# A change to a kernel

A Trainium2 kernel in Tile for eight cores. Each change is traced through the code before it is run; then its result is given, and at the end why.

## The inputs

From the reference program:

~~~python
D_MODEL = 2048
BATCH = 1
SEQ = 256
DEPTH = 2
N_MIXERS = 2
N_S5 = (DEPTH + 1) // 2
N_CONV = DEPTH // 2
S5_GROUP = 16
S5_GROUPS = D_MODEL // S5_GROUP
S5_STATE = 64
S5_CHUNK = 128
DT_MIN = 1e-3
DT_MAX = 1e-1
CONV_WIDTH = 31
D_FF = ((8 * D_MODEL + 3 * 256 - 1) // (3 * 256)) * 256
ALPHA = (2 * DEPTH) ** 0.25
BETA = (8 * DEPTH) ** -0.25
LN_EPS = 1e-5
N_MOD = 6
kernel_name = 'hybrid_s5_conformer_conv_deepnorm_adaln'
_drawn_inputs = setup_float32
def setup_float32(seed: int = 0) -> dict:
    key = jax.random.key(0)
    ks = jax.random.split(key, 24)
    f32 = jnp.float32
    D, G, P, I, F, W = D_MODEL, S5_GROUPS, S5_STATE, S5_GROUP, D_FF, CONV_WIDTH
    nrm = lambda k, shape, s: jax.random.normal(k, shape, f32) * s
    n_idx = jnp.arange(P, dtype=f32)
    return {
        'x': nrm(ks[0], (BATCH, SEQ, D), 1.0),
        'c': nrm(ks[1], (BATCH, D), 1.0),
        'ada_w': nrm(ks[2], (DEPTH, D, N_MOD * D), 0.1 * D ** -0.5),
        'ada_b': nrm(ks[3], (DEPTH, N_MOD * D), 0.01),
        'ln_g': 1.0 + nrm(ks[4], (DEPTH, 2, D), 0.01),
        'ln_b': nrm(ks[5], (DEPTH, 2, D), 0.01),
        's5_lam_re': -0.5 + nrm(ks[6], (N_S5, G, P), 0.01),
        's5_lam_im': math.pi * n_idx + nrm(ks[7], (N_S5, G, P), 0.01),
        's5_log_dt': jax.random.uniform(ks[8], (N_S5, G), f32, math.log(DT_MIN), math.log(DT_MAX)),
        's5_b_re': nrm(ks[9], (N_S5, G, P, I), (2 * I) ** -0.5),
        's5_b_im': nrm(ks[10], (N_S5, G, P, I), (2 * I) ** -0.5),
        's5_c_re': nrm(ks[11], (N_S5, G, I, P), (2 * P) ** -0.5),
        's5_c_im': nrm(ks[12], (N_S5, G, I, P), (2 * P) ** -0.5),
        's5_d': nrm(ks[13], (N_S5, D), 1.0),
        's5_w_glu': nrm(ks[14], (N_S5, D, 2 * D), BETA * D ** -0.5),
        'cv_w_pw1': nrm(ks[15], (N_CONV, D, 2 * D), D ** -0.5),
        'cv_w_dw': nrm(ks[16], (N_CONV, W, D), W ** -0.5),
        'cv_b_dw': nrm(ks[17], (N_CONV, D), 0.01),
        'cv_norm_g': 1.0 + nrm(ks[18], (N_CONV, D), 0.01),
        'cv_norm_b': nrm(ks[19], (N_CONV, D), 0.01),
        'cv_w_pw2': nrm(ks[20], (N_CONV, D, D), BETA * D ** -0.5),
        'ffn_w_gu': nrm(ks[21], (DEPTH, D, 2 * F), D ** -0.5),
        'ffn_w_down': nrm(ks[22], (DEPTH, F, D), BETA * F ** -0.5),
    }
def setup_float32(seed=0):
    import zlib
    import numpy as np
    out = dict(_drawn_inputs(seed))
    spreads = {}
    factors = {'ada_b': 6.92,
     'ln_g': 2.769,
     'ln_b': 2.701,
     's5_lam_re': 64.0,
     's5_lam_im': 64.0,
     's5_log_dt': 64.0,
     's5_b_re': 64.0,
     's5_b_im': 64.0,
     's5_c_re': 64.0,
     's5_c_im': 64.0,
     'cv_b_dw': 8.0,
     'cv_norm_g': 64.0,
     'cv_norm_b': 64.0}
    for name, (base, spread) in spreads.items():
        noise = np.random.default_rng([zlib.crc32(name.encode()), seed]).standard_normal(out[name].shape)
        drawn = base * np.exp(spread * noise) if base else spread * noise
        out[name] = __import__('jax').numpy.asarray(drawn.astype(out[name].dtype))
    for name, factor in factors.items():
        out[name] = (out[name] * factor).astype(out[name].dtype)
    return out
def setup_inputs():
    return {k: jnp.asarray(v).astype(jnp.bfloat16) for k, v in setup_float32(0).items()}
~~~

## The kernel

This version passes the check below. Parts that the changes do not touch are left out, as marked.

~~~python
import math
from concourse import bass, mybir
BF = mybir.dt.bfloat16
F32 = mybir.dt.float32
I32 = mybir.dt.int32
I16 = mybir.dt.int16
ALU = mybir.AluOpType
ACTF = mybir.ActivationFunctionType
AX = mybir.AxisListType
GROUPS = [list(range(8))]
CORES = ("core_a", "core_b", "hbm")
D = 2048
# ... lines 13 to 15 left out
W = 31
# ... lines 17 to 36 left out
def kernel(tc, ins, outs):
    from contextlib import ExitStack
    with ExitStack() as es:
        _kernel(tc, ins, outs, es)
def _kernel(tc, ins, outs, es):
    nc = tc.nc
    V, S, G, PE, SP = nc.vector, nc.scalar, nc.gpsimd, nc.tensor, nc.sync
    sync_dep = mybir.DependencyInfo(mybir.DependencyClass.Sync, mybir.DependencyReason.DATA)
    cpool = es.enter_context(tc.sbuf_pool(name="const", bufs=1))
    spool = es.enter_context(tc.sbuf_pool(name="scr", bufs=1))
    wpool = es.enter_context(tc.sbuf_pool(name="wts", bufs=1))
    psum = es.enter_context(tc.psum_pool(name="ps", bufs=1))
    def ct(shape, dt, name):
        return cpool.tile(shape, dt, name=name, tag=name)
    def st(shape, dt, tag, bufs=2):
        return spool.tile(shape, dt, name=tag, tag=tag, bufs=bufs)
    def mmps(shape=(128, 512), dt=F32):
        return psum.tile(list(shape), dt, name="mm", tag="mm", bufs=6)
    def auxps(shape=(128, 512), dt=F32):
        return psum.tile(list(shape), dt, name="aux", tag="aux", bufs=2)
    pid = SP.partition_id()
    identf = ct([128, 128], F32, "identf")
    G.memset(identf[:], 0.0)
    G.affine_select(out=identf[:], in_=identf[:], compare_op=ALU.not_equal, fill=1.0, base=0, pattern=[[-1, 128]], channel_multiplier=1)
    ident = ct([128, 128], BF, "ident")
    V.tensor_copy(ident[:], identf[:])
    NK = 41
    kvi = ct([128, NK], F32, "kvi")
    G.iota(kvi[:, 0:9], [[1, 9]], base=0, channel_multiplier=0, allow_small_or_imprecise_dtypes=True)
    G.iota(kvi[:, 9:41], [[8, 32]], base=0, channel_multiplier=0, allow_small_or_imprecise_dtypes=True)
    vrow = ct([128, 128], BF, "vrow")
# ... lines 68 to 85 stand in the diff
    lamrow = ct([8, 2, 128], BF, "lamrow")
    S.dma_start(out=lamrow[:, 0, :], in_=ins["s5_lam_re"][0].rearrange("(a e) p -> a (e p)", e=2))
    S.dma_start(out=lamrow[:, 1, :], in_=ins["s5_lam_im"][0].rearrange("(a e) p -> a (e p)", e=2))
    dtrow = ct([8, 2], BF, "dtrow")
    S.dma_start(out=dtrow[:], in_=ins["s5_log_dt"][0].rearrange("(a e) -> a e", e=2))
    braw = ct([128, 2, 8, 16], BF, "braw")
    S.dma_start(out=braw[:, 0], in_=ins["s5_b_re"][0].rearrange("(a e) p i -> (e p) a i", e=2))
    S.dma_start(out=braw[:, 1], in_=ins["s5_b_im"][0].rearrange("(a e) p i -> (e p) a i", e=2))
    craw = ct([128, 2, 2, 2, 64], BF, "craw")
    for ri, nm in enumerate(("s5_c_re", "s5_c_im")):
        src = ins[nm][0].rearrange("(h g) o p -> (g o) h p", h=2)
        S.dma_start(out=craw[:, ri, :, 0, :], in_=src)
    xtok = ct([128, 2, 256], BF, "xtok")
    S.dma_start(out=xtok[:], in_=ins["x"][0].rearrange("(b p) n -> p b n", p=128))
    OFF = {}
    o = 24
    for nm, n in (("s5_d", 2), ("ln_g", 8), ("ln_b", 8), ("cv_b_dw", 2), ("cv_w_dw", 62), ("cv_norm_g", 2), ("cv_norm_b", 2)):
        OFF[nm] = o
        o += n
    def load_vrow():
        own = bass.ds(pid * 256, 256)
        SP.dma_start(out=vrow[0:24, :], in_=ins["ada_b"].rearrange("l (m n) -> (l m) n", m=6)[:, own].rearrange("a (j n) -> a j n", n=128))
        G.dma_start(out=vrow[24:26, :], in_=ins["s5_d"].rearrange("l (j n) -> (l j) n", n=128))
        for nm in ("ln_g", "ln_b"):
            SP.dma_start(out=vrow[OFF[nm] : OFF[nm] + 8, :], in_=ins[nm].rearrange("l t n -> (l t) n")[:, own].rearrange("a (j n) -> a j n", n=128))
# ... lines 111 to 118 stand in the diff
        for q in range(2):
            t = slot()[:, 0:2048].rearrange("p (k n) -> p k n", k=8)
            for e in range(2):
                wload(t[:, 4 * e : 4 * e + 4], src[:, 8 * q + 4 * e : 8 * q + 4 * e + 4, :])
            ts.append(t)
        return lambda k, c: ts[k // 8][:, k % 8, 128 * c : 128 * c + 128]
    def load_ada(l, m):
        return load_mat(ins["ada_w"][l, :, bass.ds(pid * 256 + m * 2048, 256)])
    def load_cols(w, off):
        return load_mat(w[:, bass.ds(pid * 256 + off, 256)])
    def load_gu(l):
        ts = []
        for q in range(8):
            t = slot()[:, 0:2816].rearrange("p (k n) -> p k n", k=2)
            for gv in range(2):
                src = ins["ffn_w_gu"][l, 256 * q : 256 * q + 256, bass.ds(pid * FL + gv * FF, FL)]
                wload(t[:, :, gv * FL : gv * FL + FL], src.rearrange("(k p) n -> p k n", p=128))
            ts.append(t)
        return ts
    def load_down(l):
        ts = []
        for q in range(4):
            t = slot()
# ... lines 142 to 147 stand in the diff
    w_sc = load_ada(0, 1)
    load_vrow()
    nrow = ct([32, 128], BF, "nrow")
    for i, nm in enumerate(("cv_norm_g", "cv_norm_b")):
        G.dma_start(out=nrow[16 * i : 16 * i + 16, :], in_=ins[nm][0].rearrange("(k n) -> k n", n=128))
    w_sh = load_ada(0, 0)
    w_gt = load_ada(0, 2)
    ps = auxps()
    PE.matmul(ps[:, 0:16], lhsT=crow[:], rhs=ident[0:16, 0:16], start=True, stop=True)
    cth = ct([128, 16], F32, "cth")
    S.activation(cth[:], ps[:, 0:16], ACTF.Tanh, scale=0.5)
    ch = ct([128, 16], F32, "ch")
    V.tensor_scalar(out=ch[:], in0=ps[:, 0:16], scalar1=0.5, scalar2=None, op0=ALU.mult)
    cact = ct([128, 16], BF, "cact")
    V.scalar_tensor_tensor(out=cact[:], in0=cth[:], scalar=1.0, in1=ch[:], op0=ALU.add, op1=ALU.mult)
    ldt = ct([8, 2, 64], BF, "ldt")
    V.tensor_copy(ldt[:], dtrow[:].unsqueeze(2).broadcast_to([8, 2, 64]))
    ps = auxps()
    PE.matmul(ps[:, 0:8], lhsT=lamrow[:, 0, :], rhs=ident[0:8, 0:8], start=True, stop=True)
    PE.matmul(ps[:, 8:16], lhsT=lamrow[:, 1, :], rhs=ident[0:8, 0:8], start=True, stop=True)
    PE.matmul(ps[:, 16:24], lhsT=ldt[:].rearrange("a e p -> a (e p)"), rhs=ident[0:8, 0:8], start=True, stop=True)
# ... lines 169 to 171 left out
    S.activation(dt[:], ps[:, 16:24], ACTF.Exp)
    lrt = ct([128, 2, 8], F32, "lrt")
    V.tensor_tensor(out=lrt[:], in0=lam[:], in1=dt[:].unsqueeze(1).broadcast_to([128, 2, 8]), op=ALU.mult)
# ... lines 175 to 178 left out
    CW2 = 2 * math.pi - CW1
    PI_ = 3.1415925
    def tables_a(a, b):
# ... lines 182 to 184 left out
        V.tensor_tensor(out=angr[:, k], in0=lrt[:, 0, :].unsqueeze(1).broadcast_to(sh_), in1=kb, op=ALU.mult)
        S.activation(Emag[:, k], angr[:, k], ACTF.Exp)
        V.tensor_tensor(out=ang[:, k], in0=lrt[:, 1, :].unsqueeze(1).broadcast_to(sh_), in1=kb, op=ALU.mult)
        V.tensor_scalar(out=nr[:, k], in0=ang[:, k], scalar1=1.0 / (2 * math.pi), scalar2=MAGIC, op0=ALU.mult, op1=ALU.add)
        V.tensor_scalar(out=nr[:, k], in0=nr[:, k], scalar1=MAGIC, scalar2=None, op0=ALU.subtract)
        V.scalar_tensor_tensor(out=ang[:, k], in0=nr[:, k], scalar=-CW1, in1=ang[:, k], op0=ALU.mult, op1=ALU.add)
        V.scalar_tensor_tensor(out=ang[:, k], in0=nr[:, k], scalar=-CW2, in1=ang[:, k], op0=ALU.mult, op1=ALU.add)
        V.tensor_scalar(out=ang[:, k], in0=ang[:, k], scalar1=PI_, scalar2=-PI_, op0=ALU.min, op1=ALU.max)
    def tables_b(a, b):
        k = slice(a, b)
        S.activation(sn[:, k], ang[:, k], ACTF.Sin)
        S.activation(cs[:, k], ang[:, k], ACTF.Sin, scale=0.5)
        S.activation(cs[:, k], cs[:, k], ACTF.Square)
        V.tensor_scalar(out=cs[:, k], in0=cs[:, k], scalar1=-2.0, scalar2=1.0, op0=ALU.mult, op1=ALU.add)
# ... lines 199 to 201 left out
    V.tensor_tensor(out=pw[:, 0], in0=Emag[:, 0:9, :], in1=cs[:, 0:9, :], op=ALU.mult)
    V.tensor_tensor(out=pw[:, 1], in0=Emag[:, 0:9, :], in1=sn[:, 0:9, :], op=ALU.mult)
    pwx = st([128, 2, 9, 8, 16], BF, "gz1", 1)
    S.copy(pwx[:, 0], pw[:, 0].unsqueeze(3).broadcast_to([128, 9, 8, 16]))
    G.tensor_copy(pwx[:, 1], pw[:, 1].unsqueeze(3).broadcast_to([128, 9, 8, 16]))
    den = ct([128, 2, 8], F32, "den")
    V.tensor_tensor(out=den[:], in0=lam[:], in1=lam[:], op=ALU.mult)
    rden = ct([128, 8], F32, "rden")
    V.tensor_tensor(out=rden[:], in0=den[:, 0], in1=den[:, 1], op=ALU.add)
    V.reciprocal(rden[:], rden[:])
    rl = ct([128, 2, 8], F32, "rl")
    V.tensor_tensor(out=rl[:], in0=lam[:], in1=rden[:].unsqueeze(1).broadcast_to([128, 2, 8]), op=ALU.mult)
    am1 = ct([128, 8], F32, "am1")
    V.tensor_scalar(out=am1[:], in0=pw[:, 0, 1, :], scalar1=1.0, scalar2=None, op0=ALU.subtract)
# ... lines 216 to 218 left out
    V.tensor_tensor(out=cf[:, 0], in0=am1[:], in1=rl[:, 0], op=ALU.mult)
    V.tensor_tensor(out=tcf[:, 0], in0=ai1, in1=rl[:, 1], op=ALU.mult)
    V.tensor_tensor(out=cf[:, 1], in0=ai1, in1=rl[:, 0], op=ALU.mult)
    V.tensor_tensor(out=tcf[:, 1], in0=am1[:], in1=rl[:, 1], op=ALU.mult)
    V.tensor_tensor(out=cf[:, 0], in0=cf[:, 0], in1=tcf[:, 0], op=ALU.add)
    V.tensor_tensor(out=cf[:, 1], in0=cf[:, 1], in1=tcf[:, 1], op=ALU.subtract)
# ... lines 225 to 229 left out
    V.tensor_tensor(out=tB[0][:], in0=braw[:, 0], in1=cr_, op=ALU.mult)
    V.tensor_tensor(out=tB[1][:], in0=braw[:, 1], in1=ci_, op=ALU.mult)
    V.tensor_tensor(out=tB[2][:], in0=braw[:, 1], in1=cr_, op=ALU.mult)
    V.tensor_tensor(out=tB[3][:], in0=braw[:, 0], in1=ci_, op=ALU.mult)
    V.tensor_tensor(out=Bb[:, 0], in0=tB[0][:], in1=tB[1][:], op=ALU.subtract)
    V.tensor_tensor(out=Bb[:, 1], in0=tB[2][:], in1=tB[3][:], op=ALU.add)
    sZ = [128, 8, 8, 16]
    def pbc(ri, k0):
# ... lines 238 to 251 stand in the diff
    ps = auxps((128, 2, 2, 128), BF)
    for ri in range(2):
        for h in range(2):
            PE.transpose(ps[:, ri, h, :], craw[:, ri, h].rearrange("p d q -> p (d q)"), ident[:])
    for ri in range(2):
        for e in range(2):
            pp = slice(64 * e, 64 * e + 64)
            src = ps[pp, ri].rearrange("p h (a e o) -> p (h a) e o", a=4, e=2)[:, :, e, :]
            V.tensor_copy(Cc[pp, ri], src)
            V.tensor_scalar(out=Cp[pp, ri, :, e], in0=src, scalar1=1.0 - 2.0 * ri, scalar2=None, op0=ALU.mult)
    ps = auxps()
    PE.matmul(ps[:, 0:128], lhsT=vrow[:], rhs=ident[:], start=True, stop=True)
    vec = ct([128, 128], F32, "vec")
    S.copy(vec[:], ps[:, 0:128])
    ps = auxps()
    PE.matmul(ps[:, 0:32], lhsT=nrow[:], rhs=ident[0:32, 0:32], start=True, stop=True)
    cvn = ct([128, 2, 16], F32, "cvn")
    V.tensor_copy(cvn[:], ps[:, 0:32].rearrange("p (a k) -> p a k", a=2))
    def vcol(nm, idx=0):
        return vec[:, OFF[nm] + 2 * idx : OFF[nm] + 2 * idx + 2]
    mods = [ct([128, 6, 2], F32, f"mod{l}") for l in range(2)]
    def gemv(l, m, w):
        ps = auxps()
        for j in range(2):
            for k in range(16):
                PE.matmul(ps[:, j : j + 1], lhsT=w(k, j), rhs=cact[:, k : k + 1], start=(k == 0), stop=(k == 15))
        V.tensor_tensor(out=mods[l][:, m, :], in0=ps[:, 0:2], in1=vec[:, 12 * l + 2 * m : 12 * l + 2 * m + 2], op=ALU.add)
        return mods[l][:, m, :]
    def plus1(t, name, scale=1.0):
        r = ct([128, 2], F32, name)
        V.tensor_scalar(out=r[:], in0=t, scalar1=1.0, scalar2=scale, op0=ALU.add, op1=ALU.mult)
        return r
    def gb(l, which, sc1, sh, name):
        g = ct([128, 2], F32, name + "g")
        b = ct([128, 2], F32, name + "b")
        V.tensor_tensor(out=g[:], in0=vcol("ln_g", 2 * l + which), in1=sc1[:], op=ALU.mult)
        V.tensor_tensor(out=b[:], in0=vcol("ln_b", 2 * l + which), in1=sc1[:], op=ALU.mult)
        V.tensor_tensor(out=b[:], in0=b[:], in1=sh, op=ALU.add)
        return g, b
    H = 128
    FM = 264
# ... lines 293 to 304 stand in the diff
        sq = st([128, 2, H], F32, "sq")
        S.activation(sq[:], z, ACTF.Square)
        return sq
    def stats_mm(z, sq, dst):
# ... lines 309 to 335 stand in the diff
        dg = st([128, 2, H], F32, "dg")
        V.tensor_scalar(out=dg[:, 0, :], in0=identf[:], scalar1=y[:], scalar2=None, op0=ALU.mult)
        V.tensor_scalar(out=dg[:, 1, :], in0=identf[:], scalar1=nm[:], scalar2=None, op0=ALU.mult)
        ps = auxps()
        PE.matmul(ps[:, 0:256], lhsT=onesf[:], rhs=dg[:].rearrange("p a t -> p (a t)"), start=True, stop=True)
        ab = st([128, 2, H], dt_, "ab" if dt_ == F32 else "abb", 2)
        S.copy(ab[:], ps[:, 0:256].rearrange("p (a t) -> p a t", a=2))
        return ab
    def new_msg(gp, bp, hf):
        msg = st([128, FM], I16, "msg")
        if hf == 0:
            m = msg[:, 0:260].bitcast(BF).rearrange("p (j n) -> p j n", j=2)
            V.tensor_copy(m[:, :, 128], gp[:])
            V.tensor_copy(m[:, :, 129], bp[:])
        else:
            V.memset(msg[:, 0:260].rearrange("p (j n) -> p j n", j=2)[:, :, 128:130], 0)
        return msg
    def fill_msg(msg, z, gp):
        for j in range(2):
            V.tensor_scalar(out=msg[:, 130 * j : 130 * j + 128].bitcast(BF), in0=z[:, j, :], scalar1=gp[:, j : j + 1], scalar2=None, op0=ALU.mult)
    def mstat(t):
        return t[..., 260:264].bitcast(F32)
    def zk(zall, hf, k):
        r, j = divmod(k, 2)
        n = 130 if hf == 0 else 128
        return zall[:, r, 130 * j : 130 * j + n].bitcast(BF)
    def ztiles():
        return [st([128, 8, FM], I16, f"gz{h}", 1) for h in range(2)]
    def ytiles():
        return [st([128, 8, 256], BF, f"gy{h}", 1) for h in range(2)]
# ... lines 366 to 368 left out
        V.tensor_scalar(out=g[:], in0=vcol("ln_g", 2 * l + which), scalar1=ALPHA, scalar2=None, op0=ALU.mult)
        V.tensor_scalar(out=b[:], in0=vcol("ln_b", 2 * l + which), scalar1=ALPHA, scalar2=None, op0=ALU.mult)
        return g, b
    def ln_own(z, ab, g, b):
        sh_ = [128, 2, H]
        t = st(sh_, F32, "lnt")
        ax = st(sh_, F32, "ax")
        V.tensor_tensor(out=t[:], in0=z[:], in1=ab[:, 0, :].unsqueeze(1).broadcast_to(sh_), op=ALU.mult)
        V.tensor_tensor(out=t[:], in0=t[:], in1=ab[:, 1, :].unsqueeze(1).broadcast_to(sh_), op=ALU.add)
        for j in range(2):
            S.activation(ax[:, j, :], t[:, j, :], ACTF.Identity, scale=g[:, j : j + 1], bias=b[:, j : j + 1])
        return ax
    def fold2(ps, ab, ex):
        sh_ = [128, 2, H]
        t = st(sh_, F32, "ft", 3)
        V.tensor_tensor(out=t[:], in0=ps[:, :, 0:128], in1=ab[:, 0, :].unsqueeze(1).broadcast_to(sh_), op=ALU.mult)
        for q in range(2):
            V.scalar_tensor_tensor(out=t[:, q, :], in0=ab[:, 1, :], scalar=ex[:, q, 0:1], in1=t[:, q, :], op0=ALU.mult, op1=ALU.add)
        return t
    def exb(l, n):
# ... lines 389 to 406 stand in the diff
            def gu_tile(i):
                p = pair_ps()
                if i < 5:
                    for gv in range(2):
                        c0 = gv * (FL + 64) + 128 * i
                        for k in range(16):
                            PE.matmul(p[:, gv, 0:n], lhsT=gu[k // 2][:, k % 2, c0 : c0 + 128], rhs=zk(zall[hf], hf, k), start=(k == 0), stop=(k == 15))
                else:
                    for k in range(16):
                        PE.matmul(p[:, 0, 0:n], lhsT=gu[k // 2][:, k % 2, 640:768], rhs=zk(zall[hf], hf, k), start=(k == 0), stop=(k == 15))
                return p
            def epi(i, p):
                if hf == 0:
                    if i < 5:
                        V.tensor_copy(ex[:, i], p[:, :, 128:130])
                    else:
                        V.tensor_copy(ex[:, 5, 0], p[:, 0, 128:130])
                if i < 5:
                    t = fold2(p, ab, ex[:, i])
                    S.activation(sg[0:64, i], t[64:128, 0, :], ACTF.Silu, bias=ex[64:128, i, 0, 1:2])
                    S.activation(sg[64:128, (i - 1) % 6], t[0:64, 0, :], ACTF.Silu, bias=ex[0:64, i, 0, 1:2])
                    tvs[i] = t[:, 1, :]
                    if i == 0:
                        V.scalar_tensor_tensor(out=hid[64:128, 5, :], in0=tvs[5][64:128], scalar=ex[64:128, 5, 0, 1:2], in1=sg[64:128, 5], op0=ALU.add, op1=ALU.mult)
                    for c in [i - 1] * (i > 0) + [4] * (i == 4):
                        V.scalar_tensor_tensor(out=hid[:, c, :], in0=tvs[c], scalar=ex[:, c, 1, 1:2], in1=sg[:, c], op0=ALU.add, op1=ALU.mult)
                else:
                    t = st([128, H], F32, "ftm")
                    V.tensor_tensor(out=t[:], in0=p[:, 0, 0:128], in1=ab[:, 0, :], op=ALU.mult)
                    V.scalar_tensor_tensor(out=t[:], in0=ab[:, 1, :], scalar=ex[:, 5, 0, 0:1], in1=t[:], op0=ALU.mult, op1=ALU.add)
# ... lines 437 to 471 stand in the diff
            PE.matmul(p[:, 0:256], lhsT=ident[:], rhs=pin[:, r, :], start=(r == 0), stop=(r == 7))
        z = st([128, 2, H], F32, "z", 3)
        for j in range(2):
            V.scalar_tensor_tensor(out=z[:, j, :], in0=p[:, 128 * j : 128 * j + 128], scalar=gtf1[:, j : j + 1], in1=ax[:, j, :], op0=ALU.mult, op1=ALU.add)
        return z
    sc = gemv(0, 1, w_sc)
    sc1 = plus1(sc, "sc1_0")
    sh = gemv(0, 0, w_sh)
    ps = auxps((128, 2, 256), BF)
    for j in range(2):
        for tb in range(2):
            PE.transpose(ps[:, j, 128 * tb : 128 * tb + 128], xtok[:, tb, 128 * j : 128 * j + 128], ident[:])
    xT = ct([128, 2, 256], BF, "xT")
    S.copy(xT[:], ps[:])
    u32 = ct([128, 2, 256], F32, "u32")
    ub = ct([128, 2, 256], BF, "ub")
    for j in range(2):
        S.activation(u32[:, j, :], xT[:, j, :], ACTF.Identity, scale=sc1[:, j : j + 1], bias=sh[:, j : j + 1])
        V.tensor_scalar(out=ub[:, j, :], in0=xT[:, j, :], scalar1=sc1[:, j : j + 1], scalar2=sh[:, j : j + 1], op0=ALU.mult, op1=ALU.add)
    ax0 = ct([128, 2, 256], F32, "ax0")
    S.mul(ax0[:], xT[:], ALPHA)
    cmul(Zp, 0, Bb)
# ... lines 494 to 499 left out
    for h in range(2):
        wt = st([128, 2, 8, 128], BF, "pout", 2)
        for ri in range(2):
            ps = mmps((128, 8, 128), BF)
            for k in range(8):
                PE.transpose(ps[:, k, :], Zp[:, ri, k, 4 * h : 4 * h + 4].rearrange("p a e i -> p (a e i)"), ident[:])
            if ri == 0:
                V.tensor_copy(wt[:, ri], ps[:])
            else:
                S.copy(wt[:, ri], ps[:])
        WinT.append(wt)
    ubv = ub[:].rearrange("p j (c s) -> p j c s", s=T8)
    sps = [mmps((128, 2, 2, NC_)) for _ in range(4)]
    for h in range(2):
        for ri in range(2):
            for s in range(T8):
                for g4 in range(4):
                    pp = slice(32 * g4, 32 * g4 + 32)
                    PE.matmul(sps[g4][:, h, ri, :], lhsT=WinT[h][pp, ri, T8 - 1 - s, :], rhs=ubv[pp, h, :, s], start=(s == 0), stop=(s == T8 - 1))
    Ssb = st([128, 2, 8, NC_], F32, "Ssb", 1)
    for g4 in range(4):
        dst = Ssb[:].rearrange("p r (h g) c -> p g h r c", g=4)[:, g4]
        if g4 % 2 == 0:
            V.tensor_copy(dst, sps[g4][:])
        else:
            S.copy(dst, sps[g4][:])
    psM = auxps()
    psMv = psM[:].rearrange("p (h k o) -> p h k o", h=2, k=8)
    for gp in range(8):
        h, g4 = divmod(gp, 4)
        for k in range(8):
            for ri in range(2):
                PE.matmul(
                    psMv[32 * g4 : 32 * g4 + 32, h, k, :],
                    lhsT=Zp[:, ri, k, gp].rearrange("p e i -> p (e i)"),
                    rhs=Cp[:, ri, gp].rearrange("p e o -> p (e o)"),
                    start=(ri == 0), stop=(ri == 1),
# ... lines 537 to 541 left out
    V.tensor_tensor(out=r1[:], in0=Ssb[:, 0], in1=cosT, op=ALU.mult)
    G.tensor_tensor(out=r2[:], in0=Ssb[:, 1], in1=sinT, op=ALU.mult)
    V.tensor_tensor(out=r3[:], in0=Ssb[:, 1], in1=cosT, op=ALU.mult)
    G.tensor_tensor(out=r4[:], in0=Ssb[:, 0], in1=sinT, op=ALU.mult)
    V.tensor_tensor(out=r1[:], in0=r1[:], in1=r2[:], op=ALU.add)
    V.tensor_tensor(out=r3[:], in0=r3[:], in1=r4[:], op=ALU.subtract)
    Gs = st([128, 2, 8, NC_], F32, "Gs", 1)
    fl = lambda t: t.rearrange("p a c -> p (a c)")
    V.tensor_tensor_scan(out=fl(Gs[:, 0]), data0=fl(rho[:]), data1=fl(r1[:]), initial=0.0, op0=ALU.mult, op1=ALU.add)
    V.tensor_tensor_scan(out=fl(Gs[:, 1]), data0=fl(rho[:]), data1=fl(r3[:]), initial=0.0, op0=ALU.mult, op1=ALU.add)
    q1, q2, q3, q4 = (st(sR, F32, "rr", 4) for i in range(4))
    V.tensor_tensor(out=q1[:], in0=Gs[:, 0], in1=cosT, op=ALU.mult)
    G.tensor_tensor(out=q4[:], in0=Gs[:, 0], in1=sinT, op=ALU.mult)
    V.tensor_tensor(out=q2[:], in0=Gs[:, 1], in1=sinT, op=ALU.mult)
    G.tensor_tensor(out=q3[:], in0=Gs[:, 1], in1=cosT, op=ALU.mult)
    Hb = ct([128, 2, 8, NC_], BF, "Hb")
    V.tensor_tensor(out=Hb[:, 0], in0=q1[:], in1=q2[:], op=ALU.subtract)
    V.scalar_tensor_tensor(out=Hb[:, 1], in0=q3[:], scalar=-1.0, in1=q4[:], op0=ALU.mult, op1=ALU.subtract)
    Mbd = st([128, 2, 8, 128], BF, "gz0", 1)
    G.memset(Mbd[:], 0.0)
    G.memset(ZC[:, 1], 0.0)
    for g4 in range(4):
# ... lines 564 to 570 stand in the diff
    glu_v = load_cols(ins["s5_w_glu"][0], 0)
    glu_g = load_cols(ins["s5_w_glu"][0], 2048)
    w_shf = load_ada(0, 3)
    yt = ytiles()
    X = Exchange(yt)
    ysend = ct([128, 2, 256], BF, "ysend")
    for h in range(2):
        py = mmps()
        pyv = py[:, 0:256].rearrange("p (c s) -> p c s", s=T8)
        for k in range(T8):
            PE.matmul(pyv[:, :, k:T8], lhsT=Mbd[:, h, k, :], rhs=ubv[:, h, :, 0 : T8 - k], start=(k == 0), stop=False, skip_group_check=True)
        for j in range(T8):
            for ri in range(2):
                for g4 in range(4):
                    gp = 4 * h + g4
                    PE.matmul(
                        pyv[32 * g4 : 32 * g4 + 32, 1:NC_, j],
                        lhsT=CW[:, ri, j, gp].rearrange("p e o -> p (e o)"),
                        rhs=Hb[:, ri, gp, 0 : NC_ - 1],
                        start=False, stop=(j == T8 - 1 and ri == 1), skip_group_check=True,
                    )
        y = st([128, 256], F32, "ft", 3)
        V.scalar_tensor_tensor(out=y[:], in0=u32[:, h, :], scalar=vcol("s5_d")[:, h : h + 1], in1=py[:, 0:256], op0=ALU.mult, op1=ALU.add)
        S.activation(ysend[:, h, :], y[:], ACTF.Gelu_apprx_tanh)
        X.send(h, ysend[:, h, :])
    X.close()
    sh = gemv(0, 3, w_shf)
    g1, b1 = gb(0, 0, plus1(sc, "sc1_0f"), sh, "gb0f")
    glu = [[pair_ps(128) for j in range(2)] for hf in range(2)]
    def glu_mm(hf, j, jj, first, last):
        for q, w in enumerate((glu_v, glu_g)):
            for r in range(8):
                PE.matmul(glu[hf][j][:, q, :], lhsT=w(2 * r + jj, j), rhs=yt[jj][:, r, 128 * hf : 128 * hf + 128], start=(first and r == 0 and q == 0), stop=(last and r == 7), skip_group_check=True)
    zall = ztiles()
    zs, msgs, sqs = [], [], []
    def glu_epi(hf):
        z = st([128, 2, H], F32, "z", 3)
        for j in range(2):
            p = glu[hf][j]
            th = st([128, H], F32, "th")
            S.activation(th[:], p[:, 1, :], ACTF.Tanh, scale=0.5)
            V.scalar_tensor_tensor(out=th[:], in0=th[:], scalar=1.0, in1=p[:, 0, :], op0=ALU.add, op1=ALU.mult)
            V.scalar_tensor_tensor(out=z[:, j, :], in0=th[:], scalar=hg[:, j : j + 1], in1=ax0[:, j, 128 * hf : 128 * hf + 128], op0=ALU.mult, op1=ALU.add)
        zs.append(z)
    def pre_send(hf, z, gp, bp):
        sq = square_of(z[:])
        msg = new_msg(gp, bp, hf)
        fill_msg(msg, z, gp)
        stats_mm(z[:], sq, mstat(msg[:]))
        return msg
    for hf in range(2):
        for j in range(2):
            glu_mm(hf, j, 0, True, False)
    X = Exchange(zall)
    glu_mm(0, 0, 1, False, True)
    glu_mm(0, 1, 1, False, True)
# ... lines 627 to 698 stand in the diff
    axs = []
    for hf in range(2):
        cv = st([128, 2, H], F32, "cv")
        cmsg = new_msg(None, None, 1)
        pc = mmps()
        for j in range(2):
            for t in range(W):
                PE.matmul(pc[:, 128 * j : 128 * j + 128], lhsT=diag[:, j, t, :], rhs=vpad[:, j, 128 * hf + t : 128 * hf + t + 128], start=(t == 0), stop=(t == W - 1))
        for j in range(2):
            S.activation(cv[:, j, :], pc[:, 128 * j : 128 * j + 128], ACTF.Identity, bias=vcol("cv_b_dw")[:, j : j + 1])
# ... lines 709 to 731 stand in the diff
        s4 = [128, 8, 2, H]
        a4 = act.rearrange("p (r j) n -> p r j n", j=2)
        for c in range(4):
            rr = slice(2 * c, 2 * c + 2)
            s4 = [128, 2, 2, H]
            V.tensor_tensor(out=a4[:, rr], in0=src[:, rr, :, 0:128], in1=ab[:, 0, :].unsqueeze(1).unsqueeze(1).broadcast_to(s4), op=ALU.mult)
# ... lines 738 to 767 stand in the diff
        msg = st([128, FM], I16, "msg")
        V.memset(msg[:, 256:260], 0)
        ps = auxps((128, 256), BF)
        for j in range(2):
# ... lines 772 to 781 stand in the diff
            S.activation(ot[:, rr], fin[hf][:, rr, 0:256].bitcast(BF), ACTF.Identity, scale=y[:], bias=nm[:])
            gv = lambda i: gbo[:, i, 1024 * c : 1024 * c + 1024].rearrange("p (r n) -> p r n", n=256)
            V.tensor_tensor(out=ot[:, rr], in0=ot[:, rr], in1=gv(0), op=ALU.mult)
            V.tensor_tensor(out=ot[:, rr], in0=ot[:, rr], in1=gv(1), op=ALU.add)
            SP.dma_start(out=outs[0][0, 128 * hf : 128 * hf + 128, 1024 * c : 1024 * c + 1024].rearrange("p (r n) -> p r n", n=256), in_=ot[:, rr])
~~~

## The check

Each version is built for the chip and then run in the instruction-level simulator with its race detector on. The run must end, and the outputs must be finite and agree with the reference within bounds. A version can fail by a data race, a semaphore race, a deadlock, NaN or inf, wrong values, a read of memory that it has not written, or a refusal by the build. The simulator fills memory that was never written with NaN and refuses most reads of bytes that still belong to an earlier tile. Tile gives a tile its slot at its first write; tiles of one tag take their slots in the order in which the code first writes them, while other ready work may be reordered; a deadlock over slots is found when the kernel is built.

## Change 1, to the kernel above

~~~diff
--- before.py
+++ after.py
@@ -68,18 +68,27 @@
     V.memset(vrow[:], 0.0)
     onesf = ct([128, 128], F32, "onesf")
     V.memset(onesf[:], 1.0)
+    invd = ct([128, 1], F32, "invd")
+    V.memset(invd[:], 1.0 / D)
+    mhalf = ct([128, 1], F32, "mhalf")
+    V.memset(mhalf[:], -0.5)
     ZC = st([128, 2, 2, 8, 8, 2, 16], BF, "big16", 1)
     G.memset(ZC[:, 0], 0.0)
     Zp, CW = ZC[:, 0], ZC[:, 1]
     Cp = ct([128, 2, 8, 2, 16], BF, "Cp")
     V.memset(Cp[:], 0.0)
     hist = []
-    DEPTH = 4
+    AHEAD = 700 * 1024
     def wload(out, in_):
         d = SP.dma_start(out=out, in_=in_)
-        if len(hist) >= DEPTH:
-            tc.add_manual_dep(d.ins, hist[-DEPTH].ins.name, sync_dep, reason="dma queue depth")
-        hist.append(d)
+        size = 2 * math.prod(out.shape)
+        ahead = 0
+        for prev, n in reversed(hist):
+            if ahead >= AHEAD:
+                tc.add_manual_dep(d.ins, prev.ins.name, sync_dep, reason="dma queue depth")
+                break
+            ahead += n
+        hist.append((d, size))
         return d
     crow = ct([16, 128], BF, "crow")
     S.dma_start(out=crow[:], in_=ins["c"][0].rearrange("(k p) -> k p", p=128))
@@ -111,8 +120,9 @@
         G.dma_start(out=vrow[OFF["cv_b_dw"] : OFF["cv_b_dw"] + 2, :], in_=ins["cv_b_dw"].rearrange("l (j n) -> (l j) n", n=128))
         G.dma_start(out=vrow[OFF["cv_w_dw"] : OFF["cv_w_dw"] + 62, :], in_=ins["cv_w_dw"].rearrange("l t (j n) -> (l t j) n", n=128))
     SLOTS = 16
-    def slot(p=128):
-        return wpool.tile([128, 3072], BF, name="w", tag="w", bufs=SLOTS)
+    def slot():
+        t = wpool.tile([128, 3072], BF, name="w", tag="w", bufs=SLOTS)
+        return t
     def load_mat(src):
         ts = []
         src = src.rearrange("(k p) n -> p k n", p=128)
@@ -142,6 +152,7 @@
             w = ins["ffn_w_down"][l, :, 512 * q : 512 * q + 512]
             for a, b in ((0, 3), (3, 5)):
                 wload(t[:, 512 * a : 512 * b].rearrange("p (k n) -> p k n", k=b - a), w[64 + 128 * a : 64 + 128 * b].rearrange("(k p) n -> p k n", p=128))
+            G.memset(t[0:64, 2560:3072], 0.0)
             wload(t[64:128, 2560:3072], w[0:64, :])
             ts.append(t)
         return ts
@@ -238,14 +249,15 @@
         return pwx[:, ri, k0 : k0 + 8]
     def xbc(t):
         return t.unsqueeze(1).broadcast_to(sZ)
-    def cmul(dst, pk, x, ris=(0, 1)):
-        for ri in ris:
+    def cmul(dst, pk, x, engs=(V, V)):
+        for ri in range(2):
+            E = engs[ri]
             two = st([128, 2, 8, 8, 16], BF, f"gy{ri}", 1)
-            V.tensor_tensor(out=two[:, 0], in0=pbc(0, pk), in1=xbc(x[:, ri]), op=ALU.mult)
-            V.tensor_tensor(out=two[:, 1], in0=pbc(1, pk), in1=xbc(x[:, 1 - ri]), op=ALU.mult)
+            E.tensor_tensor(out=two[:, 0], in0=pbc(0, pk), in1=xbc(x[:, ri]), op=ALU.mult)
+            E.tensor_tensor(out=two[:, 1], in0=pbc(1, pk), in1=xbc(x[:, 1 - ri]), op=ALU.mult)
             for e in range(2):
                 pp = slice(64 * e, 64 * e + 64)
-                V.tensor_tensor(out=dst[pp, ri, :, :, e].rearrange("p k a i -> p (k a) i"), in0=two[pp, 0].rearrange("p k a i -> p (k a) i"), in1=two[pp, 1].rearrange("p k a i -> p (k a) i"), op=ALU.subtract if ri == 0 else ALU.add)
+                E.tensor_tensor(out=dst[pp, ri, :, :, e].rearrange("p k a i -> p (k a) i"), in0=two[pp, 0].rearrange("p k a i -> p (k a) i"), in1=two[pp, 1].rearrange("p k a i -> p (k a) i"), op=ALU.subtract if ri == 0 else ALU.add)
     Cc = ct([128, 2, 8, 16], BF, "Cc")
     for ri in range(2):
         V.tensor_copy(craw[:, ri, :, 1, :], craw[:, ri, :, 0, :])
@@ -293,12 +305,17 @@
     class Exchange:
         def __init__(self, tiles):
             self.t = tiles
+            self.inc = {}
             self.cm = tc.collective(replica_groups=GROUPS, shared_outs=[t[:] for t in tiles], sems=len(tiles))
             self.cc = self.cm.__enter__()
-        def send(self, i, in_, pattern="R p f -> S p R f"):
+        def trigger(self, i, in_, pattern="R p f -> S p R f"):
             kw = {"repeat": pattern} if pattern.startswith("R p f") else {"rearrange": pattern}
-            inc = self.cc.remote_dma_broadcast_einops(self.t[i][:], in_, remote_sem=self.cc.sems[i], **kw)
-            self.cc.wait_inc(self.cc.sems[i], inc, acquire=[self.t[i][:]])
+            self.inc[i] = self.cc.remote_dma_broadcast_einops(self.t[i][:], in_, remote_sem=self.cc.sems[i], **kw)
+        def wait(self, i):
+            self.cc.wait_inc(self.cc.sems[i], self.inc[i], acquire=[self.t[i][:]])
+        def send(self, i, in_):
+            self.trigger(i, in_)
+            self.wait(i)
         def close(self):
             self.cm.__exit__(None, None, None)
     def square_of(z):
@@ -309,27 +326,18 @@
         ps = auxps()
         for q, t in enumerate((z, sq[:])):
             for j in range(2):
-                PE.matmul(ps[:, q : q + 1], lhsT=t[:, j, :], rhs=onesf[:, 0:1], start=(j == 0), stop=(j == 1))
+                PE.matmul(ps[:, q : q + 1], lhsT=t[:, j, :], rhs=invd[:], start=(j == 0), stop=(j == 1))
         V.tensor_copy(dst, ps[:, 0:2])
     def token_stats(all_f32):
-        s = st([128, 2], F32, "ssum")
-        V.tensor_reduce(out=s[:], in_=all_f32.rearrange("p r f -> p f r"), axis=AX.X, op=ALU.add)
         mq = st([128, 2], F32, "smq")
-        V.tensor_scalar(out=mq[:], in0=s[:], scalar1=1.0 / D, scalar2=None, op0=ALU.mult)
+        V.tensor_reduce(out=mq[:], in_=all_f32.rearrange("p r f -> p f r"), axis=AX.X, op=ALU.add)
         w = st([128, 1], F32, "nw")
-        hw = st([128, 1], F32, "nhw")
         y = st([128, 1], F32, "ny")
-        t = st([128, 1], F32, "nt")
         nm = st([128, 1], F32, "snm")
         V.scalar_tensor_tensor(out=w[:], in0=mq[:, 0:1], scalar=mq[:, 0:1], in1=mq[:, 1:2], op0=ALU.mult, op1=ALU.subtract)
         V.tensor_scalar(out=w[:], in0=w[:], scalar1=-1.0, scalar2=0.0, op0=ALU.mult, op1=ALU.max)
         V.tensor_scalar(out=w[:], in0=w[:], scalar1=EPS, scalar2=None, op0=ALU.add)
-        V.tensor_scalar(out=t[:].bitcast(I32), in0=w[:].bitcast(I32), scalar1=1, scalar2=None, op0=ALU.arith_shift_right)
-        V.tensor_scalar(out=hw[:], in0=w[:], scalar1=-0.5, scalar2=None, op0=ALU.mult)
-        V.tensor_scalar(out=y[:].bitcast(I32), in0=t[:].bitcast(I32), scalar1=-1.0, scalar2=1597463007.0, op0=ALU.mult, op1=ALU.add)
-        for _ in range(3):
-            V.scalar_tensor_tensor(out=t[:], in0=y[:], scalar=hw[:], in1=y[:], op0=ALU.mult, op1=ALU.mult)
-            V.scalar_tensor_tensor(out=y[:], in0=t[:], scalar=1.5, in1=y[:], op0=ALU.add, op1=ALU.mult)
+        G.tensor_tensor(out=y[:], in0=w[:], in1=mhalf[:], op=ALU.pow)
         V.scalar_tensor_tensor(out=nm[:], in0=mq[:, 0:1], scalar=-1.0, in1=y[:], op0=ALU.mult, op1=ALU.mult)
         return y, nm
     def spread(y, nm, dt_=F32):
@@ -389,18 +397,17 @@
         return ct([128, n, 2, 2], F32, l)
     def pair_ps(w=130):
         return mmps()[:, 0 : 2 * w].rearrange("p (q n) -> p q n", q=2)
-    def ffn(l, zall, z_in, gtf1, gl, fill, fill2):
+    def ffn(l, zall, sts, z_in, fill, out_stage):
         gu = load_gu(l)
         dn = load_down(l)
         ga, ba = alpha_gb(l, 0, f"f{l}")
         ex = exb(f"fex{l}", 6)
         abs_, hids = [], []
-        pin = ytiles()
-        X = Exchange(pin)
         for hf in range(2):
             n = 130 if hf == 0 else 128
             hid = st([128, 6, H], BF, "hid", 2)
             hids.append(hid)
+            G.memset(hid[0:64, 5, :], 0.0)
             sg = st([128, 6, H], BF, "sg", 2)
             tvs = {}
             ab = None
@@ -437,35 +444,44 @@
                     S.activation(sg[64:128, 4], t[0:64], ACTF.Silu, bias=ex[0:64, 5, 0, 1:2])
                     tvs[5] = t
             p0 = gu_tile(5)
-            y, nm = token_stats(mstat(zall[hf]))
             p1 = gu_tile(0)
-            ab = spread(y, nm)
+            ab = spread(*sts[hf])
             abs_.append(ab)
             epi(5, p0)
             epi(0, p1)
             for i in range(1, 5):
                 epi(i, gu_tile(i))
         axs = [ln_own(z_in[hf], abs_[hf], ga, ba) for hf in range(2)]
-        for f in fill:
-            f()
-        for hf in range(2):
+        pin, out = ytiles(), ztiles()
+        X = Exchange(pin + out)
+        def down(hf):
             pout = st([128, 8, 2, H], BF, "pout", 2)
             for q in range(4):
                 p = mmps()
                 for a in range(4):
                     for k in range(6):
-                        lo = 0 if k < 5 else 64
-                        PE.matmul(p[:, 128 * a : 128 * a + 128], lhsT=dn[q][lo:128, 512 * k + 128 * a : 512 * k + 128 * a + 128], rhs=hids[hf][lo:128, k, :], start=(k == 0), stop=(k == 5))
+                        PE.matmul(p[:, 128 * a : 128 * a + 128], lhsT=dn[q][:, 512 * k + 128 * a : 512 * k + 128 * a + 128], rhs=hids[hf][:, k, :], start=(k == 0), stop=(k == 5))
                 dst = pout[:, 2 * q : 2 * q + 2].rearrange("p r j t -> p (r j t)")
                 if q % 2 == 0:
                     V.tensor_copy(dst, p[:])
                 else:
                     S.copy(dst, p[:])
-            X.send(hf, pout[:].rearrange("p r j t -> p r (j t)"), "R p S f -> S p R f")
+            X.trigger(hf, pout[:].rearrange("p r j t -> p r (j t)"), "R p S f -> S p R f")
+        for f in fill:
+            f()
+        down(0)
+        down(1)
+        X.wait(0)
+        zs = [out_stage(0, X, out, pin[0], axs[0])]
+        X.wait(1)
+        zs.append(out_stage(1, X, out, pin[1], axs[1]))
+        X.wait(2)
+        s0 = token_stats(mstat(out[0]))
+        X.trigger(3, zs[1][1][:])
+        X.wait(3)
         X.close()
-        for f in fill2:
-            f()
-        return pin, axs
+        s1 = token_stats(mstat(out[1]))
+        return out, [s0, s1], [z[0] for z in zs]
     def collect(pin, ax, gtf1):
         p = mmps()
         for r in range(8):
@@ -564,7 +580,7 @@
         pp = slice(32 * g4, 32 * g4 + 32)
         S.copy(Mbd[pp, :, :, 32 * g4 : 32 * g4 + 32].rearrange("p h k o -> p (h k) o"),
                psMv[pp].rearrange("p h k o -> p (h k) o"))
-    cmul(CW, 1, Cc)
+    cmul(CW, 1, Cc, (V, G))
     gt = gemv(0, 2, w_gt)
     hg = plus1(gt, "hg0", 0.5)
     sc = gemv(0, 4, load_ada(0, 4))
@@ -627,72 +643,74 @@
     glu_epi(0)
     glu_mm(1, 0, 1, False, True)
     msg = pre_send(0, zs[0], g1, b1)
-    X.send(0, msg[:])
+    X.trigger(0, msg[:])
     glu_mm(1, 1, 1, False, True)
     glu_epi(1)
     gtf = gemv(0, 5, load_ada(0, 5))
     gt1 = plus1(gtf, "gt1_0f")
     msg = pre_send(1, zs[1], g1, b1)
+    X.wait(0)
+    sts = [token_stats(mstat(zall[0]))]
     X.send(1, msg[:])
     X.close()
+    sts.append(token_stats(mstat(zall[1])))
     env = {}
     def mod_filler(l, m, name):
         def f():
             env[name] = gemv(l, m, load_ada(l, m))
         return f
-    pin, axs = ffn(0, zall, zs, gt1, None, [mod_filler(1, 1, "sc"), mod_filler(1, 0, "sh")], [])
-    g1, b1 = gb(0, 1, plus1(env["sc"], "sc1_1"), env["sh"], "gb1m")
     diag = st([128, 2, W, 128], BF, "big16", 1)
     for j in range(2):
         for t in range(W):
             col = OFF["cv_w_dw"] + 2 * t + j
-            V.tensor_scalar(out=diag[:, j, t, :], in0=ident[:], scalar1=vec[:, col : col + 1], scalar2=None, op0=ALU.mult)
+            G.tensor_scalar(out=diag[:, j, t, :], in0=ident[:], scalar1=vec[:, col : col + 1], scalar2=None, op0=ALU.mult)
     vpad = ct([128, 2, W - 1 + SEQ], BF, "vpad")
-    V.memset(vpad[:], 0.0)
-    def exchange_z(pin, axs, gt1, g1, b1, filler):
-        zall = ztiles()
-        X = Exchange(zall)
-        zs = []
-        for hf in range(2):
-            z = collect(pin[hf], axs[hf], gt1)
-            zs.append(z)
-            msg = pre_send(hf, z, g1, b1)
-            X.send(hf, msg[:])
-            filler(hf)
-        X.close()
-        return zall, zs
-    gt_w = {}
-    def fill_l1(hf):
+    G.memset(vpad[:], 0.0)
+    def out0(hf, X, out, pin, ax):
+        g1, b1 = env["gb"]
+        z = collect(pin, ax, gt1)
+        msg = pre_send(hf, z, g1, b1)
         if hf == 0:
-            gt_w["gt"] = gemv(1, 2, load_ada(1, 2))
-        else:
-            gt_w["scf"] = gemv(1, 4, load_ada(1, 4))
+            X.trigger(2, msg[:])
+        return z, msg
+    def fill0():
+        sc = gemv(1, 1, load_ada(1, 1))
+        sh = gemv(1, 0, load_ada(1, 0))
+        env["gb"] = gb(0, 1, plus1(sc, "sc1_1"), sh, "gb1m")
+    zall, sts, zs = ffn(0, zall, sts, zs, [fill0], out0)
+    gt = gemv(1, 2, load_ada(1, 2))
+    scf = gemv(1, 4, load_ada(1, 4))
     pw1 = [load_cols(ins["cv_w_pw1"][0], 0), load_cols(ins["cv_w_pw1"][0], 2048)]
-    zall, zs = exchange_z(pin, axs, gt1, g1, b1, fill_l1)
-    gt1 = plus1(gt_w["gt"], "gt1_1")
+    gt1 = plus1(gt, "gt1_1")
     ex = exb("pex", 2)
     hb = ct([128, 2], F32, "hb")
     abs_ = []
-    for hf in range(2):
+    def pw1_mm(hf, j):
         n = 130 if hf == 0 else 128
-        ab = None
-        for j in range(2):
-            p = pair_ps()
-            for q in range(2):
-                for k in range(16):
-                    PE.matmul(p[:, q, 0:n], lhsT=pw1[q](k, j), rhs=zk(zall[hf], hf, k), start=(k == 0), stop=(k == 15))
-            if ab is None:
-                ab = spread(*token_stats(mstat(zall[hf])))
-                abs_.append(ab)
-            if hf == 0:
-                V.tensor_copy(ex[:, j], p[:, :, 128:130])
-                V.tensor_scalar(out=hb[:, j : j + 1], in0=ex[:, j, 1, 1:2], scalar1=0.5, scalar2=None, op0=ALU.mult)
-            t = fold2(p, ab, ex[:, j])
-            th = st([128, H], F32, "th")
-            S.activation(th[:], t[:, 1, :], ACTF.Tanh, scale=0.5, bias=hb[:, j : j + 1])
-            V.tensor_scalar(out=th[:], in0=th[:], scalar1=0.5, scalar2=0.5, op0=ALU.mult, op1=ALU.add)
-            o = W - 1 + 128 * hf
-            V.scalar_tensor_tensor(out=vpad[:, j, o : o + 128], in0=t[:, 0, :], scalar=ex[:, j, 0, 1:2], in1=th[:], op0=ALU.add, op1=ALU.mult)
+        p = pair_ps()
+        for q in range(2):
+            for k in range(16):
+                PE.matmul(p[:, q, 0:n], lhsT=pw1[q](k, j), rhs=zk(zall[hf], hf, k), start=(k == 0), stop=(k == 15))
+        return p
+    def pw1_epi(hf, j, p):
+        ab = abs_[hf]
+        if hf == 0:
+            V.tensor_copy(ex[:, j], p[:, :, 128:130])
+            V.tensor_scalar(out=hb[:, j : j + 1], in0=ex[:, j, 1, 1:2], scalar1=0.5, scalar2=None, op0=ALU.mult)
+        t = fold2(p, ab, ex[:, j])
+        th = st([128, H], F32, "th")
+        S.activation(th[:], t[:, 1, :], ACTF.Tanh, scale=0.5, bias=hb[:, j : j + 1])
+        V.tensor_scalar(out=th[:], in0=th[:], scalar1=0.5, scalar2=0.5, op0=ALU.mult, op1=ALU.add)
+        o = W - 1 + 128 * hf
+        V.scalar_tensor_tensor(out=vpad[:, j, o : o + 128], in0=t[:, 0, :], scalar=ex[:, j, 0, 1:2], in1=th[:], op0=ALU.add, op1=ALU.mult)
+    pp0 = pw1_mm(0, 0)
+    abs_.append(spread(*sts[0]))
+    pw1_epi(0, 0, pp0)
+    pw1_epi(0, 1, pw1_mm(0, 1))
+    pp0 = pw1_mm(1, 0)
+    abs_.append(spread(*sts[1]))
+    pw1_epi(1, 0, pp0)
+    pw1_epi(1, 1, pw1_mm(1, 1))
     xa = alpha_gb(0, 1, "x2")
     ct_ = [st([128, 8, FM], I16, f"gz{h}", 1) for h in range(2)]
     X = Exchange(ct_)
@@ -709,23 +727,26 @@
         sq = square_of(cv[:])
         V.tensor_copy(cmsg[:, 0:260].bitcast(BF).rearrange("p (j n) -> p j n", j=2)[:, :, 0:128], cv[:])
         stats_mm(cv[:], sq, mstat(cmsg[:]))
-        X.send(hf, cmsg[:])
+        if hf == 1:
+            X.wait(0)
+            sts = [token_stats(mstat(ct_[0]))]
+        X.trigger(hf, cmsg[:])
         axs.append(ln_own(zs[hf], abs_[hf], *xa))
+    X.wait(1)
     X.close()
+    sts.append(token_stats(mstat(ct_[1])))
     w_shf = load_ada(1, 3)
     pw2 = load_mat(ins["cv_w_pw2"][0])
     shf = gemv(1, 3, w_shf)
     w_gtf = load_ada(1, 5)
-    g1, b1 = gb(1, 0, plus1(gt_w["scf"], "sc1_1f"), shf, "gb1f")
-    zall = None
+    g1, b1 = gb(1, 0, plus1(scf, "sc1_1f"), shf, "gb1f")
     cvt = ytiles()
     zs = []
     pz = []
     for hf in range(2):
-        y, nm = token_stats(mstat(ct_[hf]))
+        ab = spread(*sts[hf], BF)
         if hf == 0:
             gtf = gemv(1, 5, w_gtf)
-        ab = spread(y, nm, BF)
         sh_ = [128, 16, H]
         src = ct_[hf][:, :, 0:260].bitcast(BF).rearrange("p r (j n) -> p r j n", j=2)
         act = cvt[hf][:].rearrange("p r (j n) -> p (r j) n", j=2)
@@ -738,30 +759,32 @@
             V.tensor_tensor(out=a4[:, rr], in0=a4[:, rr], in1=ab[:, 1, :].unsqueeze(1).unsqueeze(1).broadcast_to(s4), op=ALU.add)
             for k in range(4 * c, 4 * c + 4):
                 S.activation(act[:, k, :], act[:, k, :], ACTF.Silu, scale=cvn[:, 0, k : k + 1], bias=cvn[:, 1, k : k + 1])
-        p = mmps()
-        for j in range(2):
-            for k in range(16):
-                PE.matmul(p[:, 128 * j : 128 * j + 128], lhsT=pw2(k, j), rhs=act[:, k, :], start=(k == 0 and j == 0), stop=(k == 15), skip_group_check=True)
+        p = [mmps(), mmps()]
+        for k in range(16):
+            for j in range(2):
+                PE.matmul(p[j][:, 0:128], lhsT=pw2(k, j), rhs=act[:, k, :], start=(k == 0), stop=(k == 15))
         pz.append(p)
     zall = ztiles()
     X = Exchange(zall)
     for hf in range(2):
         z = st([128, 2, H], F32, "z", 3)
         for j in range(2):
-            V.scalar_tensor_tensor(out=z[:, j, :], in0=pz[hf][:, 128 * j : 128 * j + 128], scalar=gt1[:, j : j + 1], in1=axs[hf][:, j, :], op0=ALU.mult, op1=ALU.add)
+            V.scalar_tensor_tensor(out=z[:, j, :], in0=pz[hf][j][:, 0:128], scalar=gt1[:, j : j + 1], in1=axs[hf][:, j, :], op0=ALU.mult, op1=ALU.add)
         zs.append(z)
         msg = pre_send(hf, z, g1, b1)
-        X.send(hf, msg[:])
+        if hf == 1:
+            X.wait(0)
+            sts = [token_stats(mstat(zall[0]))]
+        X.trigger(hf, msg[:])
+    X.wait(1)
     X.close()
+    sts.append(token_stats(mstat(zall[1])))
     gt1 = plus1(gtf, "gt1_1f")
-    pin, axs = ffn(1, zall, zs, gt1, None, [], [])
-    fin = [st([128, 8, FM], I16, f"gz{h}", 1) for h in range(2)]
-    X = Exchange(fin)
     gbo = st([128, 2, 2048], BF, "big16", 1)
     for i, nm_ in enumerate(("ln_g", "ln_b")):
         S.dma_start(out=gbo[:, i, :], in_=ins[nm_][1, 1:2, :].broadcast_to([128, 2048]))
-    for hf in range(2):
-        z = collect(pin[hf], axs[hf], gt1)
+    def out1(hf, X, out, pin, ax):
+        z = collect(pin, ax, gt1)
         sq = square_of(z[:])
         zb = st([128, 2, H], BF, "zb")
         V.tensor_copy(zb[:], z[:])
@@ -772,10 +795,12 @@
             PE.transpose(ps[:, 128 * j : 128 * j + 128], zb[:, j, :], ident[:])
         V.tensor_copy(msg[:, 0:256].bitcast(BF), ps[:])
         stats_mm(z[:], sq, mstat(msg[:]))
-        X.send(hf, msg[:])
-    X.close()
+        if hf == 0:
+            X.trigger(2, msg[:])
+        return z, msg
+    fin, sts, zs = ffn(1, zall, sts, zs, [], out1)
     for hf in range(2):
-        y, nm = token_stats(mstat(fin[hf]))
+        y, nm = sts[hf]
         ot = st([128, 8, 256], BF, "pout", 2)
         for c in range(2):
             rr = slice(4 * c, 4 * c + 4)
~~~

### Trace

1. Inventory, in diff order.
   - New `invd`, `mhalf` [128,1] F32. `wload` paces by bytes. `slot()` loses `p`.
   - `load_down` gains a G memset of `t[0:64, 2560:3072]`. `cmul` takes `engs`.
   - `Exchange` splits `send` into `trigger` and `wait`. `stats_mm` uses `invd`.
   - `token_stats` drops ssum/nhw/nt and gets `y` from a G `pow`.
   - `ffn` memsets `hid[0:64, 5]`, uses full-K down matmuls, and holds one collective over `pin + out` (tags gy, gz; four semaphores).
   - `cmul(CW, …, (V, G))`. The stats calls move next to the waits.
   - `diag` and `vpad` move to G and ahead of `ffn(0)`. `out0`, `fill0`, `pw1_mm`, `pw1_epi` are new.
   - pw2 takes two banks per half. `gbo` moves ahead of `ffn(1)`; `out1` is new.

2. Does the pacing make a cycle? A [128,4,256] load is 262144 B. The running sums are 262144, 524288, 786432 against 716800, so the fourth previous load is the dependency, the same as `DEPTH = 4`. A gate/up load is 128·2·704·2 = 360448 B, and two sum to 720896, so the third previous is chosen. Every edge points to an earlier SP load, so none closes a loop.

3. Weight slots: before `load_gu(0)` the loads are w_sc, w_sh, w_gt, ada(0,4), glu_v, glu_g, w_shf, ada(0,5), two slots each, 16 in all. The eight gu tiles reuse the first eight, and the four dn tiles reuse slots of w_shf, glu_v and glu_g, whose readers precede the ffn. `fill0` takes four more, the slots left of glu_v, glu_g and ada(0,5), all read by then. The G memset of dn waits for the gemv and glu matmuls that read those slots, and those need no later G work. No cycle.

4. Full-K down product: do rows 0..63 of block k=5 hold anything unwritten? `wload` covers columns 0:1536 and 1536:2560 on all partitions; rows 64:128 of 2560:3072 come from `w[0:64, :]`. The remaining quarter is `G.memset(t[0:64, 2560:3072], 0.0)`. On the other operand `G.memset(hid[0:64, 5, :], 0.0)` fills the lower half, epi(0) fills `hid[64:128, 5]`, and c = 0..4 fill the rest. The added products are 0·0, so neither NaN nor a changed sum arises.

5. `cmul` on G: tag gy1 holds `two` for ri = 1, read and written by G alone, in bf16 SBUF. Inputs `pwx` and `Cc` are SBUF; slices start at partition 0 or 64. The Trainium skill bars GpSimd only from PSUM, so the operands are in a legal memory. ZC[:,1] is zeroed by G beforehand, and Tile carries the dependency. The printed callers pass no `ris`; lines 494 to 499 are left out.

6. Statistics. 1/2048 is exact; each core contributes two sums already divided by D, and reducing over r of 8 gives mean and mean square. `w` becomes mean² − mean square, then is negated, clamped at 0 and raised by EPS, so `pow` with −0.5 has a positive base. Is `pow` legal in a GpSimd tensor_tensor? The Trainium skill does not say; operands are F32 [128,1] in SBUF, and no printed line refuses it. The two column groups in one aux bank run one after the other: column 1's start clears bits, but column 0 is complete and its data stays.

7. Lifetimes of the held stats. `ny` and `snm` have bufs 2. The glu pair (1, 2) is consumed by both `spread(*sts[hf])` calls before s0, s1 (3, 4) are written. pw1 consumes 3 and 4 before the conv pair; the BF spreads consume that pair before the pw2 pair; ffn1 consumes the next, and the last is read by the output loop. Never three alive. `z` (3 bufs): in ffn0 the two inputs are read by `ln_own` before the fourth z is needed. `msg` (2): the half 1 message is kept for trigger 3, and nothing allocates a third until the conv stage.

8. The shared collective. Could a peer write `out` over `zall`, since both use gz0/gz1 with bufs 1? `X = Exchange(pin + out)` follows both halves' gu matmuls and both `spread` calls; the zall stats were taken earlier still. The slot is therefore released by those readers before `out` takes it. `pin` reuses gy after yt (layer 0) or cvt (layer 1), whose matmuls come earlier in the code.

9. Semaphores in `ffn`: indices 0, 1 are triggered by `down(0)`, `down(1)`; wait 0; trigger 2; wait 1; wait 2; trigger 3; wait 3. Each index has its own `cc.sems[i]` and its own `inc`, so no wait can be met by another index's increment. Cross-core: trigger 2 needs only wait 0, wait 2 needs all cores' trigger 2, and trigger 3 comes after that. Each wait's triggers precede it in every core's order, so no ring forms. Reads of `pin[0]`, `pin[1]`, `out[0]`, `out[1]` each follow the wait that names that tile in `acquire`.

10. Two-index exchanges: glu, conv and pw2 do trigger 0, wait 0, stats, then trigger 1 and wait 1. Trigger 0 never depends on wait 0. `sts` is bound before the append in each.

11. Names. `out0` reads `gt1` at call time, which is gt1_0f; the gt1_1 rebinding follows the return. `env["gb"]` is set by `fill0`, run before any `out_stage`. `out1` sees gt1_1f. `pw1_mm` reads the returned `zall` before its later rebinding. `abs_[1]` is appended before `pw1_epi(1, 0, …)`.

12. `diag`: tag big16, 15872 B against ZC's 16384 B, after the CW matmuls; G reads `ident` and `vec`, both SBUF. `gbo` waits on the S queue for the conv matmuls, already issued. `vpad` zeros precede the V writes through the tile dependency.

13. pw2 banks: two per half, four alive out of 6 mm buffers, while `gemv` uses aux. Each bank holds one group with start at k=0, so the interleaved j do not clear each other's bits.

14. Space: added const tiles are two of 4 B; three small pairs disappear. Negligible growth.

15. Weighing: no step ended in a fault. The riskiest new access is the peers' write into `out` over the slots of `zall`, closed by the placement of `X = Exchange(pin + out)` after the last gu matmul. The `pow` on G remains the chief uncertainty for the build. The forecast is that the version passes.

Verdict before the run: it passes the check (chance of passing: 77 in 100).

### Result

The version passed the check.

## Why change 1 passed

A near version read memory that it had not written, or went out of bounds:

~~~text
concourse.bass_interp.WorkerFailure: Worker process crashed during simulation: 1 (exit code 1), 2 (exit code 1), 3 (exit code 1), 4 (exit code 1), 5 (exit code 1), 6 (exit code 1), 7 (exit code 1), 8 (exit code 1)
Worker 1 raised RuntimeError: Attempt to read data for sbuf tensor w_1376 (id: 133) accessed memory that's potentially conflicting with
- w_829 (line 125, id: 90)
(The other
~~~

From that version to this one:

~~~diff
--- before.py
+++ after.py
@@ -121,10 +121,6 @@
         G.dma_start(out=vrow[OFF["cv_w_dw"] : OFF["cv_w_dw"] + 62, :], in_=ins["cv_w_dw"].rearrange("l t (j n) -> (l t j) n", n=128))
     SLOTS = 16
-    nslot = [0]
     def slot():
         t = wpool.tile([128, 3072], BF, name="w", tag="w", bufs=SLOTS)
-        if nslot[0] < SLOTS:
-            V.memset(t[0:64, 2560:3072], 0.0)
-        nslot[0] += 1
         return t
     def load_mat(src):
@@ -157,4 +153,5 @@
             for a, b in ((0, 3), (3, 5)):
                 wload(t[:, 512 * a : 512 * b].rearrange("p (k n) -> p k n", k=b - a), w[64 + 128 * a : 64 + 128 * b].rearrange("(k p) n -> p k n", p=128))
+            G.memset(t[0:64, 2560:3072], 0.0)
             wload(t[64:128, 2560:3072], w[0:64, :])
             ts.append(t)
~~~

The easiest break is the last down block. `lhsT=dn[q][:, 512 * k + 128 * a : 512 * k + 128 * a + 128]` now reads all 128 partitions, but for k = 5 the loads fill only `t[64:128, 2560:3072]`. `G.memset(t[0:64, 2560:3072], 0.0)` inside `load_down` makes each down tile write the missing half of its k = 5 block before the matmul reads it.

The near version instead zeroed that half block in `slot()`, only while `nslot[0] < SLOTS`, so only for the first 16 tiles. By count, 16 tiles are taken before `load_gu(0)`: eight loads of two. The eight gate/up tiles and then the down tiles are later tenants and got no memset. The zeros in a reused slot belonged to its earlier tile.

The message says that reading `w_1376` touched bytes conflicting with `w_829`, at the allocation in `slot()`. Likely `w_1376` is a first-layer down tile and `w_829` a `w_shf` tile in the slot before it; the message does not name the roles.

The deciding rule comes from the check's text and this message: most reads through a later tile of bytes left by an earlier one are refused, this matmul's among them, whatever value they hold. On a chip the stale bytes would meet the zeroed `hid[0:64, 5, :]`; not run.

The trace in hindsight. The forecast was right. Step 4 decided it: it named the unfilled rows and the memset that covers them. Its word "quarter" is wrong: rows 0 to 63 are half of the k = 5 block. Step 3's slot count (16, then eight, then four) recounts correctly and explains the near failure.

Step 15 calls the peers' write into `out` the riskiest access; the near run shows the down tile's unfilled half block breaking first.

Step 9's "trigger 3 comes after that" holds in code order only: `wait_inc` by default executes nothing, and trigger 3 does not use the buffer that wait 2 acquires, so wait 2 does not hold trigger 3. No wait needs that order.

Step 8 shows only local release; how peers are held off is not printed.

Step 6's `pow` doubt is settled for build and simulator, not for the chip. Step 5 rested partly on left-out lines.

To carry over. When a matmul is widened to rows that a load does not fill, check that each tile zeroes those rows itself; zeroing only a slot's first tenant does not cover later tiles of the same tag.
